# A change to a kernel

A Trainium2 kernel in Tile. Each change is traced through the code before it is run; then its result is given, and at the end why.

## The inputs

From the reference program:

~~~python
D_MODEL = 1024
BATCH = 1
SEQ = 1024
DEPTH = 1
DEC_BATCH = 1
DEC_SEQ = 32
PAST_LEN = 512
CHUNK = 64
HEAD_DIM = 64
N_HEADS_A = 8
BAND_CHUNKS_A = 8
REACH_A = BAND_CHUNKS_A * CHUNK
REL_CLIP_A = 128
N_HEADS_B = 8
N_KV_B = 2
GROUP_B = N_HEADS_B // N_KV_B
WINDOW_B = 128
BAND_CHUNKS_B = WINDOW_B // CHUNK
REACH_B = BAND_CHUNKS_B * CHUNK
N_BUCKETS = 32
T5_MAX_DIST = 128
WIDTH_A = N_HEADS_A * HEAD_DIM
WIDTH_B = N_HEADS_B * HEAD_DIM
KV_WIDTH_B = N_KV_B * HEAD_DIM
MIX_WIDTH = WIDTH_A + WIDTH_B
IN_WIDTH = 3 * WIDTH_A + WIDTH_B + 2 * KV_WIDTH_B
SPLITS = (WIDTH_A, 2 * WIDTH_A, 3 * WIDTH_A, 3 * WIDTH_A + WIDTH_B, 3 * WIDTH_A + WIDTH_B + KV_WIDTH_B)
D_FF = 2816
N_MOD = 9
FFN_RES = 0.5
EPS = 1e-6
SCALE = HEAD_DIM ** -0.5
NEG_INF = -1e30
kernel_name = "hybrid_streaming_encoder_step"
_drawn_inputs = setup_inputs
def setup_inputs(seed: int = 0) -> dict:
    key = jax.random.key(seed)
    ks = iter(jax.random.split(key, 32))
    def nrm(shape, s):
        return jax.random.normal(next(ks), shape, jnp.float32) * s
    la, lb = min(REACH_A, PAST_LEN), min(REACH_B, PAST_LEN)
    return {
        "x_prompt": nrm((BATCH, SEQ, D_MODEL), 1.0),
        "x_sample": nrm((DEC_BATCH, DEC_SEQ, D_MODEL), 1.0),
        "cache_a_k": nrm((DEPTH, DEC_BATCH, la, N_HEADS_A, HEAD_DIM), 1.0),
        "cache_a_v": nrm((DEPTH, DEC_BATCH, la, N_HEADS_A, HEAD_DIM), 1.0),
        "cache_b_k": nrm((DEPTH, DEC_BATCH, lb, N_KV_B, HEAD_DIM), 1.0),
        "cache_b_v": nrm((DEPTH, DEC_BATCH, lb, N_KV_B, HEAD_DIM), 1.0),
        "c_prompt": nrm((BATCH, D_MODEL), 1.0),
        "c_sample": nrm((DEC_BATCH, D_MODEL), 1.0),
        "w_mod": nrm((DEPTH, D_MODEL, N_MOD * D_MODEL), D_MODEL ** -0.5),
        "b_mod": nrm((DEPTH, N_MOD * D_MODEL), 0.02),
        "norm_gains": 1.0 + nrm((DEPTH, 6, D_MODEL), 0.05),
        "w1_gate": nrm((DEPTH, D_MODEL, D_FF), D_MODEL ** -0.5),
        "w1_up": nrm((DEPTH, D_MODEL, D_FF), D_MODEL ** -0.5),
        "w1_down": nrm((DEPTH, D_FF, D_MODEL), D_FF ** -0.5),
        "w_in": nrm((DEPTH, D_MODEL, IN_WIDTH), D_MODEL ** -0.5),
        "w_out": nrm((DEPTH, MIX_WIDTH, D_MODEL), MIX_WIDTH ** -0.5),
        "group_gains": 1.0 + nrm((DEPTH, MIX_WIDTH), 0.05),
        "rel_bias_a": nrm((DEPTH, N_HEADS_A, 2 * REL_CLIP_A + 1), 0.2),
        "t5_bias_table": nrm((N_HEADS_B, N_BUCKETS), 0.2),
        "sinks_b": nrm((DEPTH, N_HEADS_B), 1.0),
        "w2_gate": nrm((DEPTH, D_MODEL, D_FF), D_MODEL ** -0.5),
        "w2_up": nrm((DEPTH, D_MODEL, D_FF), D_MODEL ** -0.5),
        "w2_down": nrm((DEPTH, D_FF, D_MODEL), D_FF ** -0.5),
    }
def setup_inputs(seed=0):
    import zlib
    import numpy as np
    out = dict(_drawn_inputs(seed))
    spreads = {}
    factors = {'sinks_b': 8.0}
    for name, (base, spread) in spreads.items():
        noise = np.random.default_rng([zlib.crc32(name.encode()), seed]).standard_normal(out[name].shape)
        drawn = base * np.exp(spread * noise) if base else spread * noise
        out[name] = __import__('jax').numpy.asarray(drawn.astype(out[name].dtype))
    for name, factor in factors.items():
        out[name] = (out[name] * factor).astype(out[name].dtype)
    return out
~~~

## The kernel

This version passes the check below. Parts that the changes do not touch are left out, as marked.

~~~python
from contextlib import ExitStack
import concourse.bass as bass
import concourse.tile as tile
from concourse import mybir
from concourse._compat import with_exitstack
F32 = mybir.dt.float32
F32R = mybir.dt.float32r
I32 = mybir.dt.int32
AF = mybir.ActivationFunctionType
OP = mybir.AluOpType
AX = mybir.AxisListType
PSUM = bass.MemoryType.PSUM
# ... lines 13 to 53 left out
PLAIN = 6
# ... lines 55 to 74 left out
def encoder_step(ctx: ExitStack, tc, x_prompt, x_sample, cache_a_k, cache_a_v, cache_b_k, cache_b_v,
# ... lines 76 to 82 left out
    hpool = ctx.enter_context(tc.tile_pool(name="hpool", bufs=5))
# ... lines 84 to 92 left out
        for tag, bufs in sizes.items():
# ... lines 94 to 103 left out
        return hpool.tile(shape, dt, name=name, tag="h")
# ... lines 105 to 116 left out
    def load_x(tb):
        t0, w = TB[tb]
        n = w // 128
        if tb < 2:
            X = upool.tile([128, 3, D], F32, name="X", tag="u", bufs=6)
        else:
            X = upool.tile([128, 2, D], F32, name="X2", tag="v", bufs=3)
        dma.dma_start(X, x_prompt[0, t0:t0 + 128 * n].rearrange("(c p) d -> p c d", p=128))
        xs = None
        if w % 128:
            xs = t_tile("r", [128, D], "raw", F32)
            dma.dma_start(xs[:DEC], x_sample[0])
        return X, xs
    XIN = {}
    if XFIRST:
        XIN[0] = load_x(0)
    jp = consts.tile([128, 128], I32, name="jp")
    ge.iota(jp, pattern=[[1, 128]], base=0, channel_multiplier=-1)
    ident = consts.tile([128, 128], F32, name="ident")
    ve.tensor_scalar(ident, jp, 0.0, None, op0=OP.is_equal)
    ones = consts.tile([128, 1], F32, name="ones")
    ve.memset(ones, 1.0)
    stage = s_tile([128, 128], "stage")
    dma.dma_start(stage[0:72], b_mod[0].rearrange("(r c) -> r c", c=128))
    dma.dma_start(stage[72:120], norm_gains[0].rearrange("g (r c) -> (g r) c", c=128))
    dma.dma_start(stage[120:128], group_gains[0].rearrange("(r c) -> r c", c=128))
    cst_s = s_tile([16, 128], "cst_s")
    dma.dma_start(cst_s[0:8], c_prompt[0].rearrange("(r c) -> r c", c=128))
    dma.dma_start(cst_s[8:16], c_sample[0].rearrange("(r c) -> r c", c=128))
    cp = pc("cp")
    te.transpose(cp[:, :128], stage, ident)
    te.transpose(cp[:, 128:144], cst_s, ident[:16, :16])
    cst = consts.tile([128, 128], F32, name="cst")
    ve.tensor_copy(cst, cp[:, :128])
    csil = consts.tile([128, KT, 32], F32, name="csil")
    ve.memset(csil, 0.0)
    for j in range(2):
        ae.activation(csil[:, :, j], cp[:, 128 + 8 * j:136 + 8 * j], AF.Silu)
    modT = consts.tile([128, 2, 72], F32, name="modT")
    acoef = consts.tile([128, 3, 2, KT], F32, name="acoef")
    gcoef = consts.tile([128, 3, 2, KT], F32, name="gcoef")
    def gain(i):
        return cst[:, 72 + 8 * i:80 + 8 * i]
    def mod_chunk(n):
        raws, k = [], 0
        for tag, nk in MODS[n]:
            r = t_tile(tag, [128, nk, 512], "wm")
            for i in range(0, nk, 3):
                e = min(nk, i + 3)
                dma.dma_start(r[:, i:e], w_mod[0, 128 * (k + i):128 * (k + e), 512 * n:512 * (n + 1)]
                              .rearrange("(k p) n -> p k n", p=128))
            raws += [r[:, i, :] for i in range(nk)]
            k += nk
        pm = p1("pm")
        for kk in range(2):
            for g in range(4):
                k = 2 * g + kk
                te.matmul(pm[32 * g:32 * g + 32, :], csil[:, k, :], raws[k],
                          start=kk == 0, stop=kk == 1)
        mr = h_tile([128, 512], "mr")
        ae.activation(mr, pm, AF.Copy)
        pt = p1("pmt", (128, 4, 128))
        for b in range(4):
            te.transpose(pt[:, b, :], mr[:, 128 * b:128 * b + 128], ident)
        cs = slice(4 * n, 4 * n + 4)
        ve.tensor_reduce(modT[:, :, cs], pt.rearrange("p b (g j) -> p j b g", g=4)[:, 0:2],
                         axis=AX.X, op=OP.add)
        coefs(4 * n, 4 * n + 4)
    def coefs(first, last):
        for seg in range(first // 8, (last + 7) // 8):
            lo, hi = max(first, 8 * seg), min(last, 8 * seg + 8)
            cs, ks, n = slice(lo, hi), slice(lo - 8 * seg, hi - 8 * seg), hi - lo
            ve.tensor_tensor(modT[:, :, cs], modT[:, :, cs],
                             cst[:, None, cs].to_broadcast([128, 2, n]), op=OP.add)
            sub, kind = divmod(seg, 3)
            if kind == 1:
                ve.scalar_tensor_tensor(acoef[:, sub, :, ks], modT[:, :, cs], 1.0,
                                        gain(2 * sub)[:, None, ks].to_broadcast([128, 2, n]),
                                        op0=OP.add, op1=OP.mult)
            elif kind == 2:
# ... lines 197 to 203 stand in the diff
        def fetch(i):
            if i < len(pieces):
                c0, g = pieces[i]
                w = 128 * min(3, last - c0)
                r = tiles[i] = h_tile([128, 2, 384], "wma")[:, :, :w]
                dma.dma_start(r, w_mod[0, 256 * g:256 * (g + 1), 128 * c0:128 * c0 + w]
                              .rearrange("(k p) n -> p k n", p=128))
        fetch(0)
        for i, (c0, g) in enumerate(pieces):
            n = min(3, last - c0)
            if g == 0:
                acc = [s_tile([128, 384], "macc")[:, :128 * n] for _ in range(2)]
            if i not in tiles:
# ... lines 217 to 224 stand in the diff
                for j in range(2):
                    c = csil[:, k, j:j + 1]
                    if k == 0:
                        ae.activation(acc[j], r[:, kk], AF.Copy, scale=c)
                    else:
                        ve.scalar_tensor_tensor(acc[j], r[:, kk], c, acc[j], op0=OP.mult, op1=OP.add)
                yield
            if g == 3:
                yield
                yield
                for j in range(2):
                    pt = pc("pmt", (128, 4, 128))[:, :n]
                    for b in range(n):
                        te.transpose(pt[:, b, :], acc[j][:, 128 * b:128 * b + 128], ident)
                    ve.tensor_reduce(modT[:, j, c0:c0 + n], pt, axis=AX.X, op=OP.add)
                    if j:
                        coefs(c0, c0 + n)
                    yield
    def mod_and_bias():
        bias = bias_rows()
        for _ in range(3):
            next(bias)
            yield
        for n, _ in enumerate(mod_all(16, 64)):
            if n % 4 == 3:
                next(bias, None)
            yield
        for _ in bias:
            yield
    ub = {}
    def bias_rows():
        ta = s_tile([8, 257], "ta")
        dma.dma_start(ta, rel_bias_a[0])
        ua = s_tile([8, 384], "ua")
        ve.memset(ua[:, 0:128], 0.0)
        ve.tensor_scalar(ua[:, 128:384], ta[:, 0:256], ta[:, 0:1], None, op0=OP.subtract)
        tt = s_tile([8, 32], "tt")
        dma.dma_start(tt, t5_bias_table)
        yield
        ubt = s_tile([8, 384], "ubt")
        for lo, hi, b in T5_RANGES:
            ve.tensor_copy(ubt[:, lo + 255:hi + 256], tt[:, b:b + 1].to_broadcast([8, hi - lo + 1]))
        ve.memset(ubt[:, 383:384], 0.0)
        rows = {}
        for kind, u in (("A", ua), ("B", ubt)):
            rows[kind] = dram.tile([8, 384], F32, name="rows_" + kind)
            dma.dma_start(rows[kind], u)
            ub[kind] = dram.tile([8, 128, 384], F32, name="skew_" + kind)
        yield
        for kind in "BA":
            for h in range(8):
                yield
                dma.dma_start(ub[kind][h], rows[kind][h:h + 1, :].to_broadcast([128, 384]))
                yield
        sk = consts.tile([128, 8], F32, name="sk")
        dma.dma_start(sk, bass.AP(tensor=sinks_b.tensor, offset=sinks_b.offset, ap=[[0, 128], [1, 8]]))
        sks = consts.tile([64, 4], F32, name="sks")
        for h in range(2):
            dma.dma_start(sks[32 * h:32 * h + 32], bass.AP(tensor=sinks_b.tensor, offset=sinks_b.offset + h,
                                                          ap=[[0, 32], [2, 4]]))
        nsk = consts.tile([128, 8], F32, name="nsk")
        ve.tensor_scalar(nsk, sk, -1.0, None, op0=OP.mult)
        ub["sk"], ub["sks"], ub["nsk"] = sk, sks, nsk
    def bias_tiles(kind, p, b):
        bs = s_tile([64, 160], "bias_s")
        t = ub[kind][:, :, :]
        off = t.offset + 2 * p * 128 * 384 + (128 if kind == "A" else 127)
        dma.dma_start(b, bass.AP(tensor=t.tensor, offset=off, ap=[[383, 128], [128 * 384, 2], [1, 256]]))
        for h in range(2):
            dma.dma_start(bs[32 * h:32 * h + 32], bass.AP(tensor=t.tensor, offset=off + h * 128 * 384,
                                                          ap=[[383, 32], [1, 160]]))
        ve.memset(b[0:64, :, 192:256], NEG)
        if kind == "B":
            ve.memset(b[64:128, :, 0:64], NEG)
        return bs
    def split_w(src):
        r = t_tile("r", [128, 8, 128], "raw", F32)
        dma.dma_start(r, src)
        w = t_tile("w", [128, 2, 8, 128], "w", F32R)
        ae.activation(w[:, 0], r, AF.Copy)
# ... lines 305 to 472 left out
    def begin(key, gen, first=False):
# ... lines 474 to 477 left out
    def need(key):
        while key not in done:
            step(1)
    def between(f, tb, j, H, bank=None):
        yield from resid(f, tb, j, bank)
        dma.dma_start(xs_dram[j + 1][tb], f)
        yield from norm_h(f, tb, j + 1, H, 0, bank)
    deferred = []
    def flush():
        while deferred:
            deferred.pop(0)()
    def pair_of(src, at=None):
        w = at if at is not None else t_tile("w", [128, 2, 4, 128], "w", F32R)
        ae.activation(w[:, 0], src, AF.Copy)
        deferred.append(lambda: ve.tensor_tensor(w[:, 1], src, w[:, 0], op=OP.subtract))
        return w[:, 0], w[:, 1]
    class Mat:
        def __init__(self, wm, gi):
            self.r = []
            for d in range(2):
                r = t_tile("r", [128, 4, 256], "raw")
                dma.dma_start(r, wm[0, 512 * d:512 * d + 512, 256 * gi:256 * gi + 256]
                              .rearrange("(k p) n -> p k n", p=128))
                self.r.append(r)
            self.a = {f"A{f + 1}{d + 1}": self.r[d][:, :, 128 * f:128 * f + 128] for f in range(2) for d in range(2)}
            self.done, self.places = {}, []
        def of(self, name):
            a = self.a
            if name not in a:
                x, y, op = {"S1": ("A21", "A22", OP.add), "S2": ("S1", "A11", OP.subtract),
                            "S3": ("A11", "A21", OP.subtract), "S4": ("A12", "S2", OP.subtract)}[name]
                x, y = self.of(x), self.of(y)
                a[name] = h_tile([128, 4, 128], "ws")
                ve.tensor_tensor(a[name], x, y, op=op)
            return a[name]
        def begin(self, name):
            if name not in self.done:
                self.done[name] = pair_of(self.of(name), self.places.pop(0) if self.places else None)
        def split(self, name):
            self.begin(name)
            flush()
            return self.done[name]
    class Rows:
        def __init__(self, wm, gi, whole):
            self.raw, self.w, self.whole = [], {}, {}
            for ff in (2 * gi, 2 * gi + 1):
                r = t_tile("r", [128, KT, 128], "raw")
                dma.dma_start(r, wm[0, 128 * ff:128 * ff + 128, :].rearrange("p (k n) -> p k n", n=128))
                self.raw.append(r)
            if whole:
                self.whole = {q: t_tile("ux", [128, 2, 2, 4, 128], "wd", F32R) for q in range(2)}
        def begin(self, q, hf):
            if (q, hf) not in self.w:
                at = self.whole[q][:, hf] if self.whole else None
                self.w[q, hf] = pair_of(self.raw[q][:, 4 * hf:4 * hf + 4], at)
    def product(ps, w, x, first, last):
        n = len(x[0])
        for k in range(n):
            for q, (a, b) in enumerate(((0, 0), (0, 1), (1, 0))):
                te.matmul(ps, w[a][:, k, :], x[b][k], start=first and k == 0 and q == 0,
                          stop=last and k == n - 1 and q == 2, skip_group_check=True)
    def combos(H, out, tags, parts):
        def u(tag, name):
            if tag == "ux":
                return pools["ux"].tile([128, 2, 4, 384], F32R, name=name, tag="ux")
            return upool.tile([128, 2, 4, 384], F32R, name=name, tag="u", bufs=6)
        t = out.setdefault("tiles", {})
        tags = dict(tags)
        def cut(name, s, v):
            o = t[name]
            ae.activation(o[:, 0, s, :], v, AF.Copy)
            deferred.append(lambda: ve.tensor_tensor(o[:, 1, s, :], v, o[:, 0, s, :], op=OP.subtract))
        def whole(x, s):
            z = h_tile([128, 2, 384], "z")
            ve.tensor_tensor(z, x[:, 0, s, :].bitcast(F32), x[:, 1, s, :].bitcast(F32), op=OP.add)
            return z
        def give(name):
            out[name] = [[t[name][:, e, k, :] for k in range(4)] for e in range(2)]
        steps = (slice(0, 2), slice(2, 4))
        if 0 in parts:
# ... lines 558 to 563 stand in the diff
                yield
                ve.tensor_tensor(z11, z11, z10, op=OP.subtract)
                yield
                cut("T3", s, z11)
                ve.tensor_tensor(z10, z10, z00, op=OP.subtract)
                yield
                cut("T1", s, z10)
                ve.tensor_tensor(z00, z00, z11, op=OP.add)
                yield
                cut("T2", s, z00)
                yield
            for name in ("T3", "T1", "T2"):
                give(name)
# ... lines 577 to 582 stand in the diff
                yield
                cut("T4", s, z01)
                yield
            give("T4")
    def rounds(key):
        both, n = (0, 1, 2), NF // 2
        if key == "h3":
            return [(g, (tb,)) for tb in both for g in range(LEAD)] + [(g, both) for g in range(LEAD, n)]
        return [(g, (0, 1)) for g in range(LAST)] + [(g, both) for g in range(LAST, n)] + \
            [(g, (2,)) for g in range(LAST)]
    def paces(key, r, what, blocks, n):
# ... lines 594 to 600 stand in the diff
    def ffn(key, H, tags, F, facc, wg, wu, wd, key_out, after, behind):
        plan = rounds(key)
        begun = set()
        final = {tb: max(i for i, (g, t) in enumerate(plan) if tb in t) for tb in range(3)}
        T, sl, gs, loaded = {}, {}, {}, {}
        fast = {r for r, (g, t) in enumerate(plan) if len(t) == 3 and (key == "h3" or g >= PLAIN)}
        fixed = (min(fast), len(plan) - 1) if key == "h3" else (LAST, NF // 2)
        stages = []
        for r, (gi, blocks) in enumerate(plan):
            held = [stages.pop()] if r else []
            stages += [(r, "g"), *held, (r, "u"), (r, "d")]
        def load(i):
            if i >= len(stages) or stages[i] in loaded:
                return
            r, what = stages[i]
            gi, blocks = plan[r]
            if what == "d":
                loaded[r, what] = Rows(wd, gi, key == "h1" and len(blocks) == 1)
            else:
                loaded[r, what] = Mat((wg, wu)[what == "u"], gi)
        def ready(i, piece):
            if i >= len(stages):
                return
            load(i)
            m = loaded[stages[i]]
            if stages[i][1] == "d":
                m.begin(piece, 0)
            else:
                m.begin(("A11", "A12")[piece])
        def made(r, what, f, tb, src):
            w = TB[tb][1]
            if what == "g":
                if (r, f, tb) not in sl:
                    sl[r, f, tb] = s_tile([128, 384], "sl")[:, :w]
                ae.activation(sl[r, f, tb], src, AF.Silu)
                return
            v = sl[r, f, tb]
            g = gs[r, f, tb] = g_tile([128, 2, 384], "gg", F32R)
            ve.tensor_tensor(v, v, src, op=OP.mult)
            ae.activation(g[:, 0, :w], v, AF.Copy)
            deferred.append(lambda: ve.tensor_tensor(g[:, 1, :w], v, g[:, 0, :w], op=OP.subtract))
        def half(tb, d):
            return [e[4 * d:4 * d + 4] for e in H[tb][:2]]
        def plain(r, what, m, tbs, early):
            for d in range(2):
                m.begin(f"A1{d + 1}")
            todo, last = [(f, tb) for f in range(2) for tb in tbs], None
            flush()
            for n, (f, tb) in enumerate(todo):
                if f and tb == tbs[0]:
                    for d in range(2):
                        m.begin(f"A2{d + 1}")
                    flush()
                w = TB[tb][1]
                ps = p1("gate" if what == "g" else "up")
                for d in range(2):
                    product(ps[:, :w], m.done[f"A{f + 1}{d + 1}"], half(tb, d), d == 0, d == 1)
                    if len(tbs) == 1 and f == 0:
                        m.begin(f"A2{d + 1}")
                    elif len(tbs) == 1:
                        early(d)
                if len(tbs) > 1:
                    k = n - f * len(tbs)
                    if k < 2:
                        early(k) if f else m.begin(f"A2{k + 1}")
                if last:
                    made(r, what, *last)
                flush()
                last = f, tb, ps[:, :w]
                step(paces(key, r, what, tbs, n))
            made(r, what, *last)
        def strassen(r, what, m, early):
            w, w2 = 384, TB[2][1]
            B = {"B11": half(0, 0), "B21": half(0, 1), "B22": half(1, 1)}
            banks, v = {}, {}
            def bank(name):
                if name not in banks:
                    if name in "01":
                        t = p2("g2")
                        banks["0"], banks["1"] = t[:, 0, :w2], t[:, 1, :w2]
# ... lines 681 to 683 left out
            def temp(name, f, tb):
                v[name] = s_tile([128, 384], "sl" if what == "g" else "ut")
                if what == "g":
# ... lines 687 to 690 left out
            def after_product(name):
                if name == "A12":
                    made(r, what, 0, 0, banks["a"])
                elif name == "S2":
                    plus(temp("u", 0, 1), "b", "s")
                elif name == "S3":
                    plus(v["s"], "b", "s")
                    plus(temp("c", 1, 1), "d", "s")
                    made(r, what, 1, 1, v["c"])
                elif name == "A22":
                    plus(v["s"], "e", "s")
                    made(r, what, 1, 0, v["s"])
                elif name == "A21":
                    made(r, what, 0, 2, banks["0"])
                    made(r, what, 1, 2, banks["1"])
                elif name == "S4":
                    plus(v["u"], "d", "u")
                    made(r, what, 0, 1, v["u"])
            names = [x[0] for x in STRASSEN]
            for n, (name, x, at, blk2) in enumerate(STRASSEN):
                w_ = m.done[name]
                if x == "T4" and x not in T:
                    need((key, x))
                    flush()
                if x:
                    product(bank(at), w_, B.get(x) or T[x], name in ("A11", "S2", "S1", "A22"), True)
                if blk2:
                    f, d = int(name[1]) - 1, int(name[2]) - 1
                    product(bank(str(f)), w_, half(2, d), name in ("A11", "A22"), True)
                if n == 0:
                    ae.activation(temp("s", 1, 0), banks["a"], AF.Copy)
                if n < 6:
                    m.begin(names[n + 2])
                else:
                    early(n - 6)
                if n:
                    after_product(names[n - 1])
                flush()
                if n < 5:
                    m.of(names[n + 3])
                step(paces(key, r, what, (0, 1, 2), n))
            after_product(names[-1])
        owns, ends = {}, []
        def down(r, tb, m, mp, n):
            w = TB[tb][1]
            if mp == 0:
                owns[tb] = tb not in begun
                begun.add(tb)
                if owns[tb]:
                    F[tb] = facc(tb)
                if r == final[tb]:
                    if tb == (1 if key == "h3" else 2):
                        finish()
                    owns[tb, "own"] = marked((key_out, tb), after(tb))
            ps = p2("dn")
            for s in range(2):
                k = 2 * mp + s
                for q in range(2):
                    g, (h, l) = gs[r, q, tb], m.w[q, k // 4]
                    te.matmul(ps[:, s, :w], h[:, k % 4, :], g[:, 0, :w], start=q == 0, stop=False)
                    te.matmul(ps[:, s, :w], h[:, k % 4, :], g[:, 1, :w], start=False, stop=False)
                    te.matmul(ps[:, s, :w], l[:, k % 4, :], g[:, 0, :w], start=False, stop=q == 1)
            o = F[tb][:, 2 * mp:2 * mp + 2, :]
            if owns[tb]:
                ae.activation(o, ps[:, :, :w], AF.Copy)
            else:
                ve.tensor_tensor(o, ps[:, :, :w], o, op=OP.add)
            if r == final[tb]:
                next(owns[tb, "own"])
            if key == "h3" and r == final[tb] or len(plan[r][1]) == 1 or r == 0:
                step(1)
            elif r != final[tb]:
                step(int(n in ((3, 6, 7, 8, 9) if len(plan[r][1]) == 3 else (2, 3, 5, 6))))
            if r == final[tb] and mp == KT // 2 - 1:
                side.insert(sum(x in ends for x in side) if key == "h1" else len(side), owns[tb, "own"])
                ends.append(owns[tb, "own"])
        load(0)
        yield
        load(1)
        yield
        if key == "h3":
            begin((key, 2), between(F2[2], 2, 1, H3))
        steady = ExitStack()
        for i, (r, what) in enumerate(stages):
            gi, blocks = plan[r]
            if key == "h1" and (r, what) == (0, "u"):
                continue
            if what != "d":
                for tb in blocks if r else ():
                    need((key, tb))
            if (r, what) == (min(fast), "g"):
                need((key, "T"))
# ... lines 783 to 790 stand in the diff
                flush()
                steady.close()
            load(i)
            m = loaded[r, what]
            if what == "d":
                load(i + 1)
                ending = any(r == final[tb] for tb in blocks)
                todo = [(tb, mp) for tb in blocks for mp in range(4)] if ending else \
                    [(tb, mp) for h in range(2) for tb in blocks for mp in (2 * h, 2 * h + 1)]
                for q in range(2):
                    m.begin(q, 0)
                for n, (tb, mp) in enumerate(todo):
                    flush()
                    if n < 2:
                        m.begin(n, 1)
                    if n >= len(todo) - 2:
                        ready(i + 1, n - len(todo) + 2)
                    down(r, tb, m, mp, n)
            elif key == "h1" and r == 0:
                mu = loaded[r, "u"]
                mu.places = wide() + [t_tile("r", [128, 2, 4, 128], "w", F32R)]
                for tb in blocks:
                    need((key, tb))
                    last = tb == blocks[-1]
                    plain(r, "g", m, [tb], lambda k: None)
                    plain(r, "u", mu, [tb], lambda k, last=last: last and ready(i + 2, k))
            elif r in fast:
                load(i + 1)
                for name in ("A11", "A12"):
                    m.begin(name)
                strassen(r, what, m, lambda k: ready(i + 1, k))
            else:
                load(i + 1)
                flush()
                if what == "g" and r == (PLAIN - 1 if key == "h1" else 2 * LEAD):
                    begin((key, "T"), combos(H, T, tags, (0,) if key == "h1" else (0, 1)), first=key == "h1")
                plain(r, what, m, blocks, lambda k: ready(i + 1, k))
            if what == "u" or key == "h1" and (r, what) == (0, "g"):
                behind(r, gi)
        flush()
    def wide():
        t = upool.tile([128, 3, 2, 4, 128], F32R, name="wu", tag="u", bufs=6)
        return [t[:, i] for i in range(3)]
    XT, H1 = [None] * 3, [None] * 3
    def transpose_x(tb, X, xs):
        xt = XT[tb] = u_tile(tb, "xt", F32)
        for i, (t, c0, n) in enumerate(token_tiles(tb)):
            src = xs if t == SEQ else X[:, i, :]
            pt = p2("pt", (128, KT, 128))
            for k in range(KT):
                te.transpose(pt[:, k, :n], src[:n, 128 * k:128 * k + 128], ident[:n, :n])
            for hf in range(2):
                (ae.copy if hf else ve.tensor_copy)(xt[:, 4 * hf:4 * hf + 4, c0:c0 + n], pt[:, 4 * hf:4 * hf + 4, :n])
            yield
    def start(tb):
        if tb not in XIN:
            XIN[tb] = load_x(tb)
        yield from transpose_x(tb, *XIN[tb])
        yield from norm_h(XT[tb], tb, 0, H1, 0 if tb else 4)
        if tb == 2:
            for t in range(3):
                dma.dma_start(xs_dram[0][t], XT[t])
    F1 = [None] * 3
    H2, H3 = [None] * 3, [None] * 3
    def mod_rest(r, gi):
        if r == 0:
            in_order.close()
            begin("mod", mod_and_bias())
    ffn1 = ffn("h1", H1, (("T3", "ux"), ("T1", "u"), ("T2", "ux"), ("T4", "u")), F1, lambda tb: u_tile(tb, "facc", F32),
               w1_gate, w1_up, w1_down, "h2", lambda tb: between(F1[tb], tb, 0, H2, p1 if tb == 1 else pc), mod_rest)
    first = start(0)
    for o in START:
        if o == "x":
            next(first)
        elif o == "n":
            for said in first:
                if said == "ahead":
                    break
        elif o == "w":
            next(ffn1)
# ... lines 871 to 875 left out
    for tb in range(3):
        begin(("h1", tb), start(tb) if tb else first)
# ... lines 878 to 1263 left out
    tiles, opens = [], {}
    for kind, p in [("B", p) for p in range(4)] + [("A", 0), ("A", 1)]:
        opens[len(tiles)] = [(kind, p)]
        tiles.append(TileS(kind, p))
        tiles += [(TileB if kind == "B" else TileA)(p, i) for i in range(8)]
    for _, p, i in sorted((i + LAG * (p - 2) + (0 if i < 0 else 0), p, i) for p in (2, 3) for i in range(-1, 8)):
        if i < 0:
            opens[len(tiles)] = [("A", p)]
        tiles.append(TileA(p, i) if i >= 0 else TileS("A", p))
    whole = [max(n for n, t in enumerate(tiles) if isinstance(t, TileA) and t.i // 3 == tb) for tb in range(3)]
# ... lines 1274 to 1276 left out
        for i, (key, load, run_) in enumerate(units):
# ... lines 1278 to 1333 left out
    N = len(tiles)
# ... lines 1335 to 1346 left out
        for key in opens.get(n, []):
# ... lines 1348 to 1362 left out
        at = max(-1, t - lead(t))
        todo += [(at, 0, t, 0), (at, 1, t, 1)]
    todo.sort()
    def scores(n, half):
        while todo and todo[0][:2] <= (n, half):
# ... lines 1368 to 1370 left out
            tiles[t].qk(h)
            if h == 0 and t + 1 < N and isinstance(tiles[t + 1], (TileA, TileB)):
                tiles[t + 1].pre()
    with tc.manual_schedule(engines={mybir.EngineType.PE}) if MANUAL else ExitStack():
# ... lines 1375 to 1380 left out
        for n in range(N):
# ... lines 1382 to 1398 left out
            for half in range(2):
                scores(n, half)
                tiles[n].tr(half)
                if half == 0 and n:
                    tiles[n - 1].av()
# ... lines 1404 to 1410 left out
    tiles[N - 1].av()
# ... lines 1412 to 1488 left out
~~~

## The check

Each version is built for the chip and then run in the instruction-level simulator with its race detector on. The run must end, and the outputs must be finite and agree with the reference within bounds. A version can fail by a data race, a semaphore race, a deadlock, NaN or inf, wrong values, a read of memory that it has not written, or a refusal by the build. The simulator fills memory that was never written with NaN and refuses most reads of bytes that still belong to an earlier tile. Tile gives a tile its slot at its first write; tiles of one tag take their slots in the order in which the code first writes them, while other ready work may be reordered; a deadlock over slots is found when the kernel is built.

## Change 1, to the kernel above

~~~diff
--- before.py
+++ after.py
@@ -197,7 +197,7 @@
                 ve.scalar_tensor_tensor(gcoef[:, sub, :, ks], modT[:, :, cs], 1.0 if sub == 1 else 0.5,
                                         gain(2 * sub + 1)[:, None, ks].to_broadcast([128, 2, n]),
                                         op0=OP.mult, op1=OP.mult)
-    scant = [False]
+    depth = [2]
     def mod_all(first, last):
         pieces = [(c0, g) for c0 in range(first, last, 3) for g in range(4)]
         tiles = {}
@@ -217,8 +217,9 @@
                 fetch(i)
                 yield
                 yield
-            if not scant[0]:
-                fetch(i + 1)
+            for j in range(i + 1, i + 1 + depth[0]):
+                if j not in tiles:
+                    fetch(j)
             r = tiles.pop(i)
             for kk in range(2):
                 k = 2 * g + kk
@@ -558,6 +559,7 @@
             for name in ("T3", "T1", "T2"):
                 t[name] = u(tags[name], name.lower())
             for s in steps:
+                flush()
                 z11 = whole(H[1][2][1], s)
                 z10 = whole(H[1][2][0], s)
                 z00 = whole(H[0][2][0], s)
@@ -577,6 +579,7 @@
         if 1 in parts:
             t["T4"] = u(tags["T4"], "t4")
             for s in steps:
+                flush()
                 z01 = whole(H[0][2][1], s)
                 for e in range(2):
                     ve.tensor_tensor(z01, z01, t["T2"][:, e, s, :].bitcast(F32), op=OP.subtract)
@@ -594,7 +597,7 @@
         if r == 0 or len(blocks) == 1:
             return 6 if key == "h3" else 5
         if key == "h1" and r < PLAIN:
-            return (3 if len(blocks) == 2 else 2) if what == "g" else 1
+            return 3 if what == "g" else 2
         return int(what == "g" and (n not in (1, 4) or (key, r) == ("h1", PLAIN)))
     STRASSEN = [("A11", "B11", "a", 2), ("A12", "B21", "a", 2), ("S2", "T2", "b", 0), ("S1", "T1", "d", 0),
                 ("S3", "T3", "b", 0), ("A22", "T4", "e", 2), ("A21", None, None, 2), ("S4", "B22", "d", 0)]
@@ -783,8 +786,8 @@
                 flush()
                 if key == "h1":
                     begin((key, "T4"), combos(H, T, tags, (1,)), first=True)
-            if key == "h1" and (r, what) in ((PLAIN - 1, "g"), (PLAIN, "u")):
-                scant[0] = what == "g"
+            if key == "h1" and (r, what) in ((PLAIN - 2, "u"), (PLAIN - 1, "g"), (PLAIN, "u")):
+                depth[0] = int(r == PLAIN)
             if (r, what) == (fixed[0], "g"):
                 steady.enter_context(tc.manual_schedule(engines=INLINE))
             if (r, what) == (fixed[1], "u" if key == "h3" else "g"):
~~~

### Trace

1. The diff, in order.
   - `scant = [False]` becomes `depth = [2]`, a trace-time Python count.
   - `mod_all` prefetches pieces `i + 1` to `i + depth[0]`, each an `h_tile` "wma" of [128, 2, 384], tag "h", 5 slots.
   - `combos` gains `flush()` at the head of each `s` trip, in part 0 and in part 1.
   - `paces` for h1 with `r < PLAIN` gives 3 for "g" and 2 for "u", where it gave 3 or 2 and 1.
   - The switch moves: `depth[0] = int(r == PLAIN)` at (4, "u"), (5, "g") and (6, "u").
   No shape, PSUM bank or explicit semaphore changes.

2. Does every piece get fetched once and read under the right index? First trip, i = 0: `fetch(0)` has filled `tiles[0]`, then j = 1, 2 are fetched and `tiles.pop(0)` leaves {1, 2}. At i = 1, j = 2 is present and skipped, and j = 3 is fetched. With 48 columns in groups of 3 and four g values there are 64 pieces. At i = 62, j = 63 is present and j = 64 stops at `if i < len(pieces)`. At i = 63 both are refused. No key below or equal to i is requested again, since `range(i + 1, ...)` starts above i.

3. Can the change of depth break that? At depth 0 the range is empty. While leftovers last, `if i not in tiles` is false. Once they are gone, `fetch(i)`, two yields and a pop follow. At depth 1 the loop fetches i + 1 only if missing. The loop variable `j` is reused by `for j in range(2)`, which rebinds it before `csil[:, k, j:j + 1]`. `fetch` has its own parameter. The names hold.

4. When does the switch fire? `stages` pops the previous "d" and puts it after the next "g", so the order near the switch is 4u, 5g, 4d, 5u, 6g, 5d, 6u. Depth is 2 until 4u, 0 from 4u through 5d, and 1 from 6u. The (5, "g") entry writes 0 again. Stage (0, "u") is skipped by `continue`, but it is not in the tuple.

5. Tag "h" has 5 slots. With depth 2, three wma tiles live at once: i, i+1, i+2. `combos` part 0 holds three more: z11, z10, z00. That makes 6 against 5. Under in-order engines a z write would then wait on a wma whose readers are written later. Can this meet?
   The part 0 combos begin at 5g for h1, one stage after depth becomes 0. Stage 4u runs `plain` over two or three blocks, so `todo` has 4 or 6 entries, and each ends in `step(2)`: 8 or 12 steps. The body of `step` is left out; taken as one resume per step, 8 resumes go to mod if it is alone.

6. Worst drain: mod is suspended after kk = 0 of piece i with g = 3, and i+1, i+2 are held. Resume 1 reads kk = 1, which ends piece i. Resumes 2 and 3 are the two empty yields. Resumes 4 and 5 transpose j = 0 and 1. Resumes 6 and 7 read both halves of i+1. Resume 8 starts i+2. One wma is left at 5g. With g other than 3 the drain is shorter.
   Even two left would give 2 + 3 = 5, which fits. If another generator shared the steps, the count would have to stay at three to fail. During 0 depth the `fetch(i); yield; yield` form holds one tile. So 1 + 3 = 4 at 5g.

7. New pace and the z tiles: "g" at 3 resumes per product means `combos` advances up to three yields between the `flush()` calls of `plain`. `cut` puts the low-half subtraction, which reads `v`, into `deferred`. In trip s = 0 the last cut is T2 on z00. Could trip s = 1 write three new z tiles while readers of the old three are still unissued? The added `flush()` stands before `z11 = whole(...)`, so all the deferred reads of z11, z10 and z00 are emitted first. Their slots then wait only on earlier instructions. That closes the six-z case.

8. Does the flush emit anything too soon? Each lambda is appended after the ACT copy of its high half: `ae.activation(w[:, 0], src, AF.Copy)` in `pair_of`, `ae.activation(g[:, 0, :w], ...)` in `made`, `ae.activation(o[:, 0, s, :], ...)` in `cut`. Every operand is therefore already written in program order, and Tile supplies the cross-engine waits. The lambdas only issue a DVE op, so `flush` cannot re-enter itself. Arguments of `cut` and `pair_of` are bound per call, so later `s` values do not leak in.
   Emission from inside `down` (after `m.begin(n, 1)`) merely moves the subtraction earlier than the next loop's `flush()`.

9. Does any z get overwritten before its deferred read? z11 after `cut("T3", s, z11)` is only read by the z00 addition. z10 is subtracted before `cut("T1", ...)` and z00 is added before `cut("T2", ...)`. None is rewritten after its cut. In part 1, z01 subtracts both halves of T2: `t["T2"][:, e, s, :]`. In the h3 call, `(0, 1)`, the low half of s = 1 was deferred at the end of part 0; the new flush at part 1 issues it before the read. For h1, part 1 begins after a `flush()` at 6g. Both read written bytes.

10. Strassen's "ws" tiles (S1 to S4) share tag "h", with z01 of T4 beside them in 6g. Depth there is 0, so mod adds at most one tile, as much as the removed branch allowed. From 6u, depth 1 equals the former unconditional `fetch(i + 1)`. In the h3 phase no line raises depth again.

11. Depth 2 in rounds 0 to 4: other "h" users there include whatever `norm_h` holds in `start(0)`, `start(1)` and `start(2)`, whose lines are left out; `plain` takes no "ws". Mod begins at `mod_rest` with r = 0, where `in_order.close()` is called first; until `steady` opens at LAST the engines are not bound by `INLINE`. Then two slots remain for anything else, and a mod reader depends only on its DMA, `csil` and `acc`. A stall would need an unseen holder of three or more.

12. Faster pace: mod and bias finish earlier, so the `modT`, `acoef` and `gcoef` columns needed by h2 come sooner, never later. `paces` is called only from `plain` and `strassen`, with "g" or "u". The arithmetic in `acc` is the same order, k = 0 by ACT then DVE additions, so values do not move.

13. Weighing: the riskiest new access is the third live wma in tag "h" beside three z tiles, closed by `depth[0] = int(r == PLAIN)` at (4, "u") plus 8 steps of drain. The z overlap is closed by the new `flush()`. The residue is a slot deadlock through unseen `norm_h` holdings. The forecast is that the version passes.

Verdict before the run: it passes the check (chance of passing: 83 in 100).

### Result

The version passed the check. It also gave the right result on a Trainium2 chip.

## Why change 1 passed

A near version deadlocked:

~~~text
DeadlockException: Deadlock detected!
Tile raw_3520 (needed by I-3521, InstDMACopy from kernel.py::500) is waiting for a slot of tag 'r' of pool 'f1r' (bufs=4); all of that tag's slots are held by raw_3089, raw_3091, raw_3322, raw_3324.
Tile z_3172 (needed by I-3173, InstTensorTensor from kernel.py::553) is waiting for a slot of tag 'h' of pool 'hpool' (bufs=5); all of that tag's slots are held by wma_3084, z_3127, z_3129, z_3168, z_3170.
If the tiles on a line above must be live at the same time, raise bufs= for their tag or give some of them another tag.
  line 1486, in kernel: with _tile.TileContext(nc, schedule_with_timeline_sim=True) as tc:
~~~

From that version to this one:

~~~diff
--- before.py
+++ after.py
@@ -560,4 +560,5 @@
                 t[name] = u(tags[name], name.lower())
             for s in steps:
+                flush()
                 z11 = whole(H[1][2][1], s)
                 z10 = whole(H[1][2][0], s)
@@ -579,4 +580,5 @@
             t["T4"] = u(tags["T4"], "t4")
             for s in steps:
+                flush()
                 z01 = whole(H[0][2][1], s)
                 for e in range(2):
~~~

The tightest place is part 0 of `combos` during stage (5, "g"). `cut` defers its low-half subtraction, so a z slot stays held until `flush()` issues that read.

With `return 3 if what == "g" else 2`, and all resumes likely going to `combos`, resume 3 cuts T3 and `plain` then flushes. Resumes 4, 5 and 6 run together: they cut T1 and T2 and enter trip s = 1. The readers of the old z10 and z00 are still in `deferred` when three new z tiles are written.

The near version shows this. It lacks the `flush()` before `z11 = whole(H[1][2][1], s)`, and its message lists four held z tiles and `wma_3084` in five slots, with `z_3172` waiting. Likely these are the two old tiles, two of the new trio, and the third new one waiting. The stalled DMA for tag 'r' is likely a consequence.

The added line issues those two reads first, so old slots wait only on instructions already emitted. Depth 0 from (4, "u") leaves one wma: 1 + 3 = 4 of 5 slots. The rule comes from the message and the code: under in-order engines at least one slot of the tag must come free without waiting for an instruction behind the waiter on its engine.

The trace in hindsight. The forecast was right. Step 7 decided it: the `flush()` before `z11 = whole(...)` issues the deferred reads before three new z tiles are written. Its count is off: "closes the six-z case" should be five z tiles (two old, three new) plus one wma, six tiles for five slots. A flush between resumes 3 and 4 has already issued the T3 subtraction.

Step 6's one remaining wma agrees with the lone `wma_3084` in the near version's message, though its "one resume per step" was assumed because `step` is left out. Its sentence "With g other than 3 the drain is shorter" is false for g = 2: the four extra yields then fall in piece i+1, and resume 8 again starts i+2, so the drain is as long and still leaves one wma. Step 11 rested on the unprinted `norm_h`; the pass settles its deadlock doubt for this build. The correct chip result supports the values argued in steps 9 and 12.

To carry over. When a change quickens a generator that queues deferred reads of pooled tiles, group its resumes between flushes and count old tiles with unissued readers, the new tiles and other users of the tag against `bufs`. Check that those readers are issued before the next trip's first write.
